# A change to a kernel

A Trainium2 kernel in Tile for eight cores. Each change is traced through the code before it is run; then its result is given, and at the end why.

## The inputs

From the reference program:

~~~python
D_MODEL = 1024
BATCH = 1
SEQ = 1024
DEPTH = 1
MEM_LEN = 256
EPS = 1e-6
SSD_HEADS = 16
SSD_HEAD_DIM = 64
SSD_INNER = SSD_HEADS * SSD_HEAD_DIM
SSD_GROUPS = 2
SSD_STATE = 128
SSD_CONV = 4
SSD_CHUNK = 128
SSD_CONV_DIM = SSD_INNER + 2 * SSD_GROUPS * SSD_STATE
DT_MIN = 0.001
DT_MAX = 0.1
GMLP_GROUPS = 8
GMLP_INNER = 1024
GMLP_GROUP_DIM = GMLP_INNER // GMLP_GROUPS
GMLP_CHUNK = 128
XA_HEADS = 4
XA_HEAD_DIM = 256
XA_INNER = XA_HEADS * XA_HEAD_DIM
N_BRANCH = 3
BRANCH_WIDTH = 1024
IN_DIM = SSD_INNER + SSD_CONV_DIM + SSD_HEADS + 2 * GMLP_INNER + XA_INNER + N_BRANCH * D_MODEL
PEER_HEADS = 8
PEER_N_KEYS = 128
PEER_N_EXPERTS = PEER_N_KEYS * PEER_N_KEYS
PEER_QUERY_DIM = 256
PEER_HALF = PEER_QUERY_DIM // 2
PEER_TOPK = 16
PEER_TOKEN_BLOCK = 128
kernel_name = 'hybrid_ssd_gmlp_memxattn_peer'
_first_inputs = setup_float32
_narrow_inputs = setup_float32
~~~

The reference program's inputs, by name, type and shape, before any split over the cores:

~~~text
x: bfloat16 [1, 1024, 1024]
mem: bfloat16 [1, 256, 1024]
ln_mix: bfloat16 [1, 1024]
w_in: bfloat16 [1, 1024, 8720]
conv_w: bfloat16 [1, 4, 1536]
conv_b: bfloat16 [1, 1536]
dt_bias: bfloat16 [1, 16]
a_log: bfloat16 [1, 16]
d_skip: bfloat16 [1, 16]
ssd_norm: bfloat16 [1, 1024]
gmlp_norm: bfloat16 [1, 1024]
w_spatial: bfloat16 [1, 8, 128, 128]
b_spatial: bfloat16 [1, 8, 128]
ln_mem: bfloat16 [1, 1024]
w_mem_kv: bfloat16 [1, 1024, 2048]
w_branch: bfloat16 [1, 3, 1024, 1024]
w_out: bfloat16 [1, 1024, 1024]
ln_ffn: bfloat16 [1, 1024]
w_peer_q: bfloat16 [1, 1024, 2048]
peer_keys: bfloat16 [1, 8, 2, 128, 128]
peer_u: bfloat16 [1, 16384, 1024]
peer_v: bfloat16 [1, 16384, 1024]
ln_final: bfloat16 [1024]
~~~

## The kernel

This version passes the check below.

~~~python
import concourse.bass as bass
from concourse import mybir
from concourse.kernels.custom_comms.mesh import (
    tile_mesh_allgather_device,
    tile_mesh_alltoall_device,
)
F32 = mybir.dt.float32
BF = mybir.dt.bfloat16
FH = mybir.dt.float16
I32 = mybir.dt.int32
AF = mybir.ActivationFunctionType
ALU = mybir.AluOpType
AX = mybir.AxisListType
CORES = ("core_a", "core_b", "hbm")
GROUPS = [list(range(8))]
P = 128
EPS = 1e-6
NEG = -3.0e38
def input_shard_spec():
    return {
        "peer_u": (None, CORES, None),
        "peer_v": (None, CORES, None),
        "w_spatial": (None, CORES, None, None),
        "b_spatial": (None, CORES, None),
        "ssd_norm": (None, CORES),
        "gmlp_norm": (None, CORES),
        "dt_bias": (None, CORES),
        "a_log": (None, CORES),
        "d_skip": (None, CORES),
    }
def row_bc(dram_row, parts, n):
    return dram_row.rearrange("(o n) -> o n", o=1).to_broadcast([parts, n])
def kernel(tc, ins, outs):
    nc = tc.nc
    out = outs[0]
    pid = nc.partition_id()
    grp = pid // 4
    head = pid // 2
    par = pid % 2
    def pool(name, side, bufs=1, **kw):
        return tc.sbuf_pool(name=name, bufs=bufs, side=side, **kw)
    x_d = ins["x"][0]
    w_d = ins["w_in"][0]
    cm = pool("const", "left")
    const = cm.__enter__()
    psm = tc.psum_pool(name="ps", bufs=1)
    psum = psm.__enter__()
    def pbank(dtype=F32, tag="mm", bufs=6):
        n = 512 if dtype in (F32, I32) else 1024
        return psum.tile([P, n], dtype, name="pb", tag=tag, bufs=bufs)
    ident_f = const.tile([P, P], F32, name="ident_f")
    nc.gpsimd.memset(ident_f[:], 1.0)
    nc.gpsimd.affine_select(out=ident_f[:], in_=ident_f[:], compare_op=ALU.is_equal, fill=0.0,
                            base=0, pattern=[[-1, P]], channel_multiplier=1)
    ident_h = const.tile([P, P], FH, name="ident_h")
    nc.vector.tensor_copy(ident_h[:], ident_f[:])
    ident_b = const.tile([P, P], BF, name="ident_b")
    nc.vector.tensor_copy(ident_b[:], ident_f[:])
    triu = const.tile([P, P], F32, name="triu")
    nc.gpsimd.memset(triu[:], 1.0)
    nc.gpsimd.affine_select(out=triu[:], in_=triu[:], compare_op=ALU.is_ge, fill=0.0,
                            base=0, pattern=[[1, P]], channel_multiplier=-1)
    iota_i = const.tile([P, P], I32, name="iota_i")
    nc.gpsimd.iota(iota_i[:], pattern=[[1, P]], base=0, channel_multiplier=0)
    iota_b = const.tile([P, P], BF, name="iota_b")
    nc.vector.tensor_copy(iota_b[:], iota_i[:])
    ones_b = const.tile([P, P], BF, name="ones_b")
    nc.vector.memset(ones_b[:], 1.0)
    ones_f = const.tile([P, P], F32, name="ones_f")
    nc.vector.memset(ones_f[:], 1.0)
    mhalf = const.tile([P, 16], F32, name="mhalf")
    nc.vector.memset(mhalf[:], -0.5)
    def rstd_of(dst, ssq, n, inv):
        nc.gpsimd.tensor_scalar(dst, ssq, inv, EPS, op0=ALU.mult, op1=ALU.add)
        nc.gpsimd.tensor_tensor(dst, dst, mhalf[:, :n], op=ALU.pow)
    wbm = pool("wb", "right")
    wbp = wbm.__enter__()
    sndm = pool("snd", "right")
    snd = sndm.__enter__()
    am = pool("phA", "left")
    pa = am.__enter__()
    nm_ = pool("norm", "right")
    pn = nm_.__enter__()
    lng = pn.tile([P, 1024], BF, name="lng")
    nc.scalar.dma_start(out=lng[:], in_=row_bc(ins["ln_mix"][0], P, 1024))
    xt = []
    for r in range(8):
        t = pn.tile([P, 1024], BF, name="xt", tag="xt", bufs=4)
        nc.sync.dma_start(out=t[:], in_=x_d[r * P:(r + 1) * P, :])
        xt.append(t)
    wk = w_d.rearrange("(k p) n -> p k n", p=P)
    def wload(name, col, n):
        t = pa.tile([P, 8, n], BF, name=name)
        nc.sync.dma_start(out=t[:], in_=wk[:, :, bass.ds(col, n)])
        return t
    w_x = wload("w_x", 1024 + pid * 128, 128)
    w_B = wload("w_B", 2048 + grp * 128, 128)
    w_C = wload("w_C", 2304 + grp * 128, 128)
    w_dt = wload("w_dt", 2560 + pid * 2, 2)
    w_v = wload("w_v", 3600 + pid * 128, 128)
    w_z = wload("w_z", pid * 128, 128)
    w_u = wload("w_u", 2576 + pid * 128, 128)
    mem_t = pn.tile([P, 2, 1024], BF, name="mem_t")
    nc.sync.dma_start(out=mem_t[:], in_=ins["mem"][0].rearrange("(r p) d -> p r d", p=P))
    lnm = pn.tile([P, 1024], BF, name="lnm")
    nc.sync.dma_start(out=lnm[:], in_=row_bc(ins["ln_mem"][0], P, 1024))
    wkv_d = ins["w_mem_kv"][0].rearrange("(k p) n -> p k n", p=P)
    w_k = pa.tile([P, 8, 256], BF, name="w_k")
    nc.sync.dma_start(out=w_k[:], in_=wkv_d[:, :, bass.ds(head * 256, 256)])
    w_vv = pa.tile([P, 8, 256], BF, name="w_vv")
    nc.sync.dma_start(out=w_vv[:], in_=wkv_d[:, :, bass.ds(1024 + head * 256, 256)])
    w_q = wload("w_q", 4624 + head * 256, 256)
    w_g = pa.tile([P, 8, 3, 128], BF, name="w_g")
    for n in range(3):
        nc.sync.dma_start(out=w_g[:, :, n, :], in_=wk[:, :, bass.ds(5648 + n * 1024 + pid * 128, 128)])
    cw = pa.tile([P, 3, 4], BF, name="cw")
    cbv = pa.tile([P, 3], BF, name="cbv")
    for i, off in enumerate((pid * 128, 1024 + grp * 128, 1280 + grp * 128)):
        nc.gpsimd.dma_start(out=cw[:, i, :], in_=ins["conv_w"][0].rearrange("k c -> c k")[bass.ds(off, 128), :])
        nc.gpsimd.dma_start(out=cbv[:, i:i + 1], in_=ins["conv_b"][0].rearrange("(c o) -> c o", o=1)[bass.ds(off, 128), :])
    cwf = pa.tile([P, 3, 4], F32, name="cwf")
    nc.vector.tensor_copy(cwf[:], cw[:])
    cbf = pa.tile([P, 3], F32, name="cbf")
    nc.vector.tensor_copy(cbf[:], cbv[:])
    dtb = pa.tile([P, 2], BF, name="dtb")
    nc.gpsimd.dma_start(out=dtb[:], in_=row_bc(ins["dt_bias"][0], P, 2))
    alg = pa.tile([P, 2], BF, name="alg")
    nc.gpsimd.dma_start(out=alg[:], in_=row_bc(ins["a_log"][0], P, 2))
    dsk = pa.tile([P, 1], BF, name="dsk")
    for h in range(2):
        nc.gpsimd.dma_start(out=dsk[h * 64:(h + 1) * 64, :], in_=row_bc(ins["d_skip"][0][h:h + 1], 64, 1))
    dskf = pa.tile([P, 1], F32, name="dskf")
    nc.vector.tensor_copy(dskf[:], dsk[:])
    sng = pa.tile([P, 1], BF, name="sng")
    nc.gpsimd.dma_start(out=sng[:], in_=ins["ssd_norm"][0].rearrange("(c o) -> c o", o=1))
    sngf = pa.tile([P, 1], F32, name="sngf")
    nc.vector.tensor_copy(sngf[:], sng[:])
    gmg = pa.tile([P, P], BF, name="gmg")
    nc.gpsimd.dma_start(out=gmg[:], in_=row_bc(ins["gmlp_norm"][0], P, P))
    bsp = pa.tile([1, P], BF, name="bsp")
    nc.gpsimd.dma_start(out=bsp[:], in_=ins["b_spatial"][0])
    wsp = pa.tile([P, P], BF, name="wsp")
    nc.gpsimd.dma_start(out=wsp[:], in_=ins["w_spatial"][0, 0])
    wb = wbp.tile([P, 2, 8, 1024], BF, name="wb")
    def wb_load(dst, n):
        for k in range(0, 8, 4):
            nc.sync.dma_start(out=dst[:, k:k + 4, :],
                              in_=ins["w_branch"][0, n].rearrange("(k p) d -> p k d", p=P)[:, k:k + 4, :])
    for n in range(2):
        wb_load(wb[:, n], n)
    send = snd.tile([P, 8, 388], BF, name="send")
    gsend = snd.tile([P, 8, 384], FH, name="gsend")
    nc.vector.memset(send[:, :, 384:388], 0.0)
    hT = pa.tile([P, 8, 1024], FH, name="hT")
    memT = pa.tile([P, 8, 256], FH, name="memT")
    def norm_T(src, gain, dstT, col, alt):
        junk = pn.tile([P, 1024], BF, name="junk", tag="junk", bufs=2)
        ssq = pn.tile([P, 1], F32, name="ssq", tag="ssq", bufs=4)
        if alt:
            nc.scalar.activation(junk[:], src, AF.Square, accum_out=ssq[:])
        else:
            nc.vector.tensor_tensor_reduce(junk[:], src, src, 1.0, 0.0, ALU.mult, ALU.add, ssq[:])
        rs = pn.tile([P, 1], F32, name="rs", tag="rs", bufs=4)
        rstd_of(rs[:], ssq[:], 1, 1.0 / 1024)
        xh = pn.tile([P, 1024], FH, name="xh", tag="xh", bufs=2)
        nc.vector.tensor_scalar(xh[:], src, rs[:], None, op0=ALU.mult)
        xg = pn.tile([P, 1024], FH, name="xg", tag="xg", bufs=2)
        nc.vector.tensor_mul(xg[:], xh[:], gain)
        pt = pbank(FH)
        for k in range(8):
            nc.tensor.transpose(pt[:, k * P:(k + 1) * P], xg[:, k * P:(k + 1) * P], ident_h[:])
        nc.scalar.copy(dstT[:, :, col:col + P], pt[:].rearrange("p (k t) -> p k t", k=8))
    for r in range(8):
        norm_T(xt[r][:], lng[:], hT, r * P, r % 2)
    for r in range(2):
        norm_T(mem_t[:, r, :], lnm[:], memT, r * P, r % 2)
    nm_.__exit__(None, None, None)
    p2m = pool("phA2", "right", reuse_waits="tile")
    pa2 = p2m.__enter__()
    recv = pa2.tile([P, 8, 388], BF, name="recv")
    grecv = pa2.tile([P, 8, 384], FH, name="grecv")
    def projT(w, c0, n, rhs, evac):
        for t2 in range(2):
            ps = pbank()
            for k in range(8):
                nc.tensor.matmul(ps[:n, :], lhsT=w[:, k, c0:c0 + n], rhs=rhs[:, k, t2 * 512:(t2 + 1) * 512],
                                 start=(k == 0), stop=(k == 7))
            evac(t2, ps)
    xbc = []
    for i, w in enumerate((w_x, w_B, w_C)):
        pre = pa.tile([P, 1028], FH, name="pre%d" % i)
        nc.vector.memset(pre[:, 0:4], 0.0)
        def ev(t2, ps, pre=pre):
            nc.scalar.copy(pre[:, 4 + t2 * 512: 4 + (t2 + 1) * 512], ps[:])
        projT(w, 0, P, hT, ev)
        dg = pa.tile([P, 4, P], FH, name="dg", tag="dg", bufs=2)
        for k in range(4):
            nc.vector.tensor_scalar(dg[:, k, :], ident_h[:], cwf[:, i, k:k + 1], None, op0=ALU.mult)
        o = pa.tile([P, 1024], BF, name="xbc%d" % i)
        for t2 in range(2):
            ps = pbank()
            for k in range(4):
                nc.tensor.matmul(ps[:], lhsT=dg[:, k, :], rhs=pre[:, t2 * 512 + k + 1: t2 * 512 + k + 513],
                                 start=(k == 0), stop=(k == 3))
            nc.scalar.activation(o[:, t2 * 512:(t2 + 1) * 512], ps[:], AF.Silu, bias=cbf[:, i:i + 1])
        xbc.append(o)
    xT, BT, CT = xbc
    psd = pbank()
    for r in range(8):
        for k in range(8):
            nc.tensor.matmul(psd[:, r * 2:r * 2 + 2], lhsT=hT[:, k, r * P:(r + 1) * P], rhs=w_dt[:, k, :],
                             start=(k == 0), stop=(k == 7))
    dtv = pa.tile([P, 8, 2], F32, name="dtv")
    nc.vector.tensor_add(dtv[:], psd[:, 0:16].rearrange("p (r h) -> p r h", h=2),
                         dtb[:].unsqueeze(1).to_broadcast([P, 8, 2]))
    sp1 = pa.tile([P, 8, 2], F32, name="sp1")
    nc.scalar.activation(sp1[:], dtv[:], AF.Abs)
    nc.scalar.activation(sp1[:], sp1[:], AF.Exp, scale=-1.0)
    nc.scalar.activation(sp1[:], sp1[:], AF.Ln, bias=1.0)
    nc.vector.scalar_tensor_tensor(dtv[:], dtv[:], 0.0, sp1[:], op0=ALU.max, op1=ALU.add)
    aex = pa.tile([P, 2], F32, name="aex")
    nc.scalar.activation(aex[:], alg[:], AF.Exp)
    adt = pa.tile([P, 8, 2], F32, name="adt")
    nc.vector.scalar_tensor_tensor(adt[:], dtv[:], -1.0, aex[:].unsqueeze(1).to_broadcast([P, 8, 2]),
                                   op0=ALU.mult, op1=ALU.mult)
    psc = pbank()
    nc.tensor.matmul(psc[:, 0:16], lhsT=triu[:], rhs=adt[:].rearrange("p r h -> p (r h)"), start=True, stop=True)
    acs = pa.tile([P, 8, 2], F32, name="acs")
    nc.vector.tensor_copy(acs[:], psc[:, 0:16].rearrange("p (r h) -> p r h", h=2))
    tra = pa.tile([P, 2, 8, P], F32, name="tra", tag="big8", bufs=3)
    for h in range(2):
        for r in range(8):
            nc.vector.tensor_scalar(tra[:, h, r, :], triu[:], adt[:, r, h:h + 1], None, op0=ALU.mult)
    seg = pa.tile([P, 2, 8, P], F32, name="seg", tag="big8", bufs=3)
    Eb = pa.tile([P, 2, 8, P], F32, name="Eb", tag="big8", bufs=3)
    alast = pa.tile([P, 8, 2], F32, name="alast")
    for h in range(2):
        for r4 in range(2):
            ps = pbank()
            nc.tensor.matmul(ps[:], lhsT=ones_f[:], rhs=tra[:, h, r4 * 4:(r4 + 1) * 4, :].rearrange("p r t -> p (r t)"),
                             start=True, stop=True)
            pv = ps[:].rearrange("p (r t) -> p r t", t=P)
            for rr in range(4):
                r = r4 * 4 + rr
                nc.vector.tensor_scalar(seg[:, h, r, :], pv[:, rr, :], acs[:, r, h:h + 1], 0.0,
                                        op0=ALU.subtract, op1=ALU.min)
            nc.scalar.activation(Eb[:, h, r4 * 4:(r4 + 1) * 4, :], pv, AF.Exp)
            nc.vector.tensor_copy(alast[:, r4 * 4:(r4 + 1) * 4, h], pv[:, :, P - 1])
    segE = pa.tile([P, 2, 8, P], BF, name="segE")
    for h in range(2):
        nc.scalar.activation(segE[:, h], seg[:, h], AF.Exp)
    dec = pa.tile([P, 8, 2], F32, name="dec")
    nc.vector.tensor_sub(dec[:], alast[:], acs[:])
    nc.scalar.activation(dec[:], dec[:], AF.Exp)
    ptx = pbank(BF)
    for r in range(8):
        nc.tensor.transpose(ptx[:, r * P:(r + 1) * P], xT[:, r * P:(r + 1) * P], ident_b[:])
    xdt = pa.tile([P, 16, 64], BF, name="xdt")
    nc.vector.tensor_mul(xdt[:], ptx[:].rearrange("p (a b) -> p a b", b=64),
                         dtv[:].rearrange("p r h -> p (r h)").unsqueeze(2).to_broadcast([P, 16, 64]))
    xdd = pa.tile([P, 16, 64], BF, name="xdd")
    nc.gpsimd.tensor_tensor(xdd[:], xdt[:], dec[:].rearrange("p r h -> p (r h)").unsqueeze(2).to_broadcast([P, 16, 64]),
                            op=ALU.mult)
    ptb = pbank(BF)
    for r in range(8):
        nc.tensor.transpose(ptb[:, r * P:(r + 1) * P], BT[:, r * P:(r + 1) * P], ident_b[:])
    Btok = pa.tile([P, 8, P], BF, name="Btok")
    nc.scalar.copy(Btok[:], ptb[:].rearrange("p (r n) -> p r n", n=P))
    S = pa.tile([P, 8, P], F32, name="S")
    Sb = pa.tile([P, 8, P], BF, name="Sb")
    for r4 in range(2):
        ps = pbank()
        for rr in range(4):
            r = r4 * 4 + rr
            if r == 7:
                continue
            nc.tensor.matmul(ps[:, rr * P:(rr + 1) * P], lhsT=Btok[:, r, :],
                             rhs=xdd[:, 2 * r:2 * r + 2, :].rearrange("p a b -> p (a b)"), start=True, stop=True)
        for rr in range(4):
            r = r4 * 4 + rr
            if r == 7:
                continue
            if r == 0:
                nc.vector.tensor_copy(S[:, 1, :], ps[:, 0:P])
            else:
                for h in range(2):
                    nc.vector.scalar_tensor_tensor(
                        S[:, r + 1, h * 64:(h + 1) * 64], S[:, r, h * 64:(h + 1) * 64], Eb[:, h, r, P - 1:P],
                        ps[:, rr * P + h * 64: rr * P + (h + 1) * 64], op0=ALU.mult, op1=ALU.add)
            nc.gpsimd.tensor_copy(Sb[:, r + 1, :], S[:, r + 1, :])
    cbm = pa.tile([P, 8, P], BF, name="cbm")
    for r4 in range(2):
        ps = pbank()
        for rr in range(4):
            r = r4 * 4 + rr
            nc.tensor.matmul(ps[:, rr * P:(rr + 1) * P], lhsT=BT[:, r * P:(r + 1) * P], rhs=CT[:, r * P:(r + 1) * P],
                             start=True, stop=True)
        nc.vector.tensor_mul(cbm[:, r4 * 4:(r4 + 1) * 4, :], ps[:].rearrange("p (r t) -> p r t", t=P),
                             triu[:].unsqueeze(1).to_broadcast([P, 4, P]))
    MT = segE
    Cs = pa.tile([P, 2, 8, P], BF, name="Cs")
    for h in range(2):
        nc.vector.tensor_mul(MT[:, h], segE[:, h], cbm[:])
        nc.vector.tensor_mul(Cs[:, h], Eb[:, h], CT[:].rearrange("p (r t) -> p r t", t=P))
    zs = pa.tile([P, 1024], F32, name="zs")
    def evz(t2, ps):
        nc.scalar.activation(zs[:, t2 * 512:(t2 + 1) * 512], ps[:], AF.Silu)
    projT(w_z, 0, P, hT, evz)
    y2 = pa.tile([P, 1024], F32, name="y2")
    y3 = pa.tile([P, 1024], BF, name="y3")
    for r4 in range(2):
        ps = pbank()
        for rr in range(4):
            r = r4 * 4 + rr
            for h in range(2):
                o = ps[h * 64:(h + 1) * 64, rr * P:(rr + 1) * P]
                nc.tensor.matmul(o, lhsT=xdt[:, 2 * r + h, :], rhs=MT[:, h, r, :], start=True, stop=(r == 0))
                if r > 0:
                    nc.tensor.matmul(o, lhsT=Sb[:, r, h * 64:(h + 1) * 64], rhs=Cs[:, h, r, :], start=False, stop=True)
        sl = slice(r4 * 512, (r4 + 1) * 512)
        nc.vector.scalar_tensor_tensor(y2[:, sl], xT[:, sl], dskf[:], ps[:], op0=ALU.mult, op1=ALU.add)
        nc.vector.scalar_tensor_tensor(send[:, r4 * 4:(r4 + 1) * 4, 0:P], y2[:, sl].rearrange("p (r t) -> p r t", t=P),
                                       sngf[:], zs[:, sl].rearrange("p (r t) -> p r t", t=P), op0=ALU.mult, op1=ALU.mult)
        nc.gpsimd.tensor_tensor(y3[:, sl], y2[:, sl], zs[:, sl], op=ALU.mult)
    sq3 = pa.tile([P, 1024], BF, name="sq3", tag="sq")
    nc.scalar.activation(sq3[:], y3[:], AF.Square)
    pss = pbank()
    for r in range(8):
        nc.tensor.matmul(pss[:, r:r + 1], lhsT=sq3[:, r * P:(r + 1) * P], rhs=ones_b[:, 0:1], start=True, stop=True)
    nc.vector.tensor_copy(send[:, :, 384], pss[:, 0:8])
    nc.vector.tensor_sub(send[:, :, 385], pss[:, 0:8], send[:, :, 384])
    vg = pa.tile([P, 8, P], FH, name="vg")
    for r4 in range(2):
        ps = pbank()
        for rr in range(4):
            r = r4 * 4 + rr
            for k in range(8):
                nc.tensor.matmul(ps[:, rr * P:(rr + 1) * P], lhsT=hT[:, k, r * P:(r + 1) * P], rhs=w_v[:, k, :],
                                 start=(k == 0), stop=(k == 7))
        nc.scalar.activation(vg[:, r4 * 4:(r4 + 1) * 4, :], ps[:].rearrange("p (r t) -> p r t", t=P), AF.Gelu_apprx_tanh)
    vsq = pa.tile([P, 8, P], BF, name="vsq", tag="sq")
    nc.vector.tensor_mul(vsq[:], vg[:], vg[:])
    vss = pa.tile([P, 8], F32, name="vss")
    nc.vector.reduce_sum(vss[:], vsq[:], axis=AX.X)
    vall = pa.tile([P, 8, 8], F32, name="vall")
    tile_mesh_allgather_device(tc, vall[:], vss[:], "R p f -> S p R f", replica_groups=GROUPS)
    vsum = pa.tile([P, 8], F32, name="vsum")
    nc.vector.reduce_sum(vsum[:], vall[:].rearrange("p c r -> p r c"), axis=AX.X)
    vrs = pa.tile([P, 8], F32, name="vrs")
    rstd_of(vrs[:], vsum[:], 8, 1.0 / 1024)
    vn = pa.tile([P, 8, P], FH, name="vn")
    for r in range(8):
        nc.vector.scalar_tensor_tensor(vn[:, r, :], vg[:, r, :], vrs[:, r:r + 1], gmg[:], op0=ALU.mult, op1=ALU.mult)
    uT = pa.tile([P, 1024], BF, name="uT")
    def evu(t2, ps):
        nc.scalar.activation(uT[:, t2 * 512:(t2 + 1) * 512], ps[:], AF.Gelu_apprx_tanh)
    projT(w_u, 0, P, hT, evu)
    ptw = pbank(BF)
    nc.tensor.transpose(ptw[:, 0:P], wsp[:], ident_b[:])
    wsT = pa.tile([P, P], BF, name="wsT")
    nc.vector.tensor_mul(wsT[:], ptw[:, 0:P], triu[:])
    for r4 in range(2):
        ps = pbank()
        for rr in range(4):
            r = r4 * 4 + rr
            nc.tensor.matmul(ps[:, rr * P:(rr + 1) * P], lhsT=vn[:, r, :], rhs=wsT[:], start=True, stop=False)
            nc.tensor.matmul(ps[:, rr * P:(rr + 1) * P], lhsT=ones_b[0:1, :], rhs=bsp[:], start=False, stop=True)
        nc.vector.tensor_mul(send[:, r4 * 4:(r4 + 1) * 4, P:2 * P], ps[:].rearrange("p (r t) -> p r t", t=P),
                             uT[:, r4 * 512:(r4 + 1) * 512].rearrange("p (r t) -> p r t", t=P))
    KT = pa.tile([P, 2, 256], FH, name="KT")
    ps = pbank()
    for d in range(2):
        for k in range(8):
            nc.tensor.matmul(ps[:, d * 256:(d + 1) * 256], lhsT=w_k[:, k, d * P:(d + 1) * P], rhs=memT[:, k, :],
                             start=(k == 0), stop=(k == 7))
    nc.scalar.copy(KT[:], ps[:].rearrange("p (d m) -> p d m", d=2))
    Vm = pa.tile([P, 2, 256], BF, name="Vm")
    ps = pbank()
    for m in range(2):
        for k in range(8):
            nc.tensor.matmul(ps[:, m * 256:(m + 1) * 256], lhsT=memT[:, k, m * P:(m + 1) * P], rhs=w_vv[:, k, :],
                             start=(k == 0), stop=(k == 7))
    nc.scalar.copy(Vm[:], ps[:].rearrange("p (d m) -> p d m", d=2))
    hTq = pa.tile([P, 8, 8, 64], FH, name="hTq", tag="big8", bufs=3)
    nc.sync.dma_start(out=hTq[:].rearrange("p k r t -> p (k r) t"),
                      in_=hT[:].rearrange("p k (r t) -> p (k r) t", t=P)[:, :, bass.ds(par * 64, 64)])
    qT = pa2.tile([P, 2, 512], FH, name="qT")
    for d in range(2):
        ps = pbank()
        for k in range(8):
            nc.tensor.matmul(ps[:], lhsT=w_q[:, k, d * P:(d + 1) * P], rhs=hTq[:, k].rearrange("p r t -> p (r t)"),
                             start=(k == 0), stop=(k == 7))
        nc.scalar.copy(qT[:, d, :], ps[:])
    ea = pa2.tile([P, 4, 256], BF, name="ea")
    pa_n = pa2.tile([P, 4, 256], BF, name="pa_n")
    nmx = pa.tile([P, 4], F32, name="nmx")
    sm = pa.tile([P, 4], F32, name="sm")
    for j2 in range(2):
        ps = pbank()
        for jj in range(2):
            j = j2 * 2 + jj
            for d in range(2):
                nc.tensor.matmul(ps[:, jj * 256:(jj + 1) * 256], lhsT=qT[:, d, j * P:(j + 1) * P], rhs=KT[:, d, :],
                                 start=(d == 0), stop=(d == 1))
        pv = ps[:].rearrange("p (j m) -> p j m", j=2)
        nc.vector.reduce_max(nmx[:, j2 * 2:j2 * 2 + 2], pv, axis=AX.X)
        nc.vector.tensor_scalar(nmx[:, j2 * 2:j2 * 2 + 2], nmx[:, j2 * 2:j2 * 2 + 2], -1.0 / 16, None, op0=ALU.mult)
        for jj in range(2):
            j = j2 * 2 + jj
            nc.scalar.activation(ea[:, j, :], pv[:, jj, :], AF.Exp, bias=nmx[:, j:j + 1], scale=1.0 / 16,
                                 accum_out=sm[:, j:j + 1])
    rsm = pa.tile([P, 4], F32, name="rsm")
    nc.vector.reciprocal(rsm[:], sm[:])
    pT = pa2.tile([P, 2, 4, P], BF, name="pT")
    ptp = pbank(BF)
    for j in range(4):
        nc.vector.tensor_scalar(pa_n[:, j, :], ea[:, j, :], rsm[:, j:j + 1], None, op0=ALU.mult)
        for m in range(2):
            nc.tensor.transpose(ptp[:, m * 512 + j * P: m * 512 + (j + 1) * P], pa_n[:, j, m * P:(m + 1) * P], ident_b[:])
    nc.vector.tensor_copy(pT[:], ptp[:].rearrange("p (m j t) -> p m j t", m=2, t=P))
    for d in range(2):
        ps = pbank()
        for m in range(2):
            nc.tensor.matmul(ps[:], lhsT=Vm[:, m, d * P:(d + 1) * P], rhs=pT[:, m].rearrange("p j t -> p (j t)"),
                             start=(m == 0), stop=(m == 1))
        nc.scalar.copy(send[:, :, 256 + d * 64: 256 + (d + 1) * 64], ps[:].rearrange("p (r t) -> p r t", t=64))
    for r in range(8):
        ps = pbank()
        for k in range(8):
            nc.tensor.matmul(ps[:, 0:384], lhsT=hT[:, k, r * P:(r + 1) * P],
                             rhs=w_g[:, k].rearrange("p n d -> p (n d)"), start=(k == 0), stop=(k == 7))
        nc.scalar.activation(gsend[:, r, :], ps[:, 0:384], AF.Tanh, scale=0.5)
    tile_mesh_alltoall_device(tc, grecv[:], gsend[:], replica_groups=GROUPS)
    tile_mesh_alltoall_device(tc, recv[:], send[:], replica_groups=GROUPS)
    am.__exit__(None, None, None)
    rm = pool("phR", "left")
    pr = rm.__enter__()
    UT = pr.tile([P, 8, 2048], BF, name="UT")
    xnT = pr.tile([P, 8, P], FH, name="xnT")
    x2 = pr.tile([P, 1024], F32, name="x2")
    lnfin = pr.tile([P, 1024], BF, name="lnfin")
    bm = pool("phB", "left")
    pb = bm.__enter__()
    wb2 = pb.tile([P, 8, 1024], BF, name="wb2")
    wb_load(wb2[:], 2)
    wo = pb.tile([P, 8, 1024], BF, name="wo")
    nc.sync.dma_start(out=wo[:], in_=ins["w_out"][0].rearrange("(k p) d -> p k d", p=P))
    wpq = pb.tile([P, 8, 2048], BF, name="wpq")
    for k in range(0, 8, 4):
        nc.sync.dma_start(out=wpq[:, k:k + 4, :],
                          in_=ins["w_peer_q"][0].rearrange("(k p) d -> p k d", p=P)[:, k:k + 4, :])
    xown = pb.tile([P, 1024], BF, name="xown")
    nc.sync.dma_start(out=xown[:], in_=x_d[bass.ds(pid * P, P), :])
    lnf = pb.tile([P, 1024], BF, name="lnf")
    nc.sync.dma_start(out=lnf[:], in_=row_bc(ins["ln_ffn"][0], P, 1024))
    nc.sync.dma_start(out=lnfin[:], in_=row_bc(ins["ln_final"], P, 1024))
    ud = ins["peer_u"][0].rearrange("(e p) d -> p e d", p=P)
    for e in range(16):
        ur = pb.tile([P, 1024], BF, name="ur", tag="ur", bufs=3)
        nc.sync.dma_start(out=ur[:], in_=ud[:, e, :])
        pt = pbank(BF)
        for k in range(8):
            nc.tensor.transpose(pt[:, k * P:(k + 1) * P], ur[:, k * P:(k + 1) * P], ident_b[:])
        if e % 2:
            nc.scalar.copy(UT[:, :, e * P:(e + 1) * P], pt[:].rearrange("p (k t) -> p k t", k=8))
        else:
            nc.vector.tensor_copy(UT[:, :, e * P:(e + 1) * P], pt[:].rearrange("p (k t) -> p k t", k=8))
    keysT = pb.tile([P, 16, P], BF, name="keysT")
    for a in range(2):
        kr = pb.tile([P, 8, P], BF, name="kr", tag="ur", bufs=3)
        nc.sync.dma_start(out=kr[:], in_=ins["peer_keys"][0].rearrange("h i k d -> k (h i) d")[:, a * 8:(a + 1) * 8, :])
        pt = pbank(BF)
        for k in range(8):
            nc.tensor.transpose(pt[:, k * P:(k + 1) * P], kr[:, k, :], ident_b[:])
        nc.scalar.copy(keysT[:, a * 8:(a + 1) * 8, :], pt[:].rearrange("p (k t) -> p k t", k=8))
    nc.vector.tensor_scalar(grecv[:], grecv[:], 1.0, None, op0=ALU.add)
    ssum = pb.tile([P, 1], F32, name="ssum")
    nc.vector.reduce_sum(ssum[:], recv[:, :, 384:386], axis=AX.XY)
    rs0 = pb.tile([P, 1], F32, name="rs0")
    rstd_of(rs0[:], ssum[:], 1, 1.0 / 1024)
    ymc = pb.tile([P, 4, 2, 2, 64], BF, name="ymc", tag="xn")
    for s in range(2):
        nc.vector.tensor_copy(ymc[:, :, :, s, :],
                              recv[:].rearrange("p (h s) f -> p h s f", s=2)[:, :, s, 256:384]
                              .rearrange("p h (d t) -> p h d t", d=2))
    mg = pb.tile([P, 3, 1024], BF, name="mg")
    for c2 in range(2):
        for n in range(3):
            ps = pbank()
            for k in range(8):
                if n < 2:
                    lhs = recv[:, k, n * P:(n + 1) * P]
                else:
                    lhs = ymc[:, k // 2, k % 2].rearrange("p s t -> p (s t)")
                nc.tensor.matmul(ps[:], lhsT=lhs, rhs=(wb[:, n] if n < 2 else wb2)[:, k, c2 * 512:(c2 + 1) * 512],
                                 start=(k == 0), stop=(k == 7))
            gv = grecv[:, c2 * 4:(c2 + 1) * 4, n * P:(n + 1) * P]
            ov = mg[:, n, c2 * 512:(c2 + 1) * 512].rearrange("p (c d) -> p c d", d=P)
            pv = ps[:].rearrange("p (c d) -> p c d", d=P)
            if n == 0:
                nc.vector.scalar_tensor_tensor(ov, pv, rs0[:], gv, op0=ALU.mult, op1=ALU.mult)
            else:
                nc.vector.tensor_mul(ov, pv, gv)
    mT = pb.tile([P, 8, P], BF, name="mT")
    for c2 in range(2):
        ps = pbank()
        for kk in range(4):
            k = c2 * 4 + kk
            for n in range(3):
                nc.tensor.matmul(ps[:, kk * P:(kk + 1) * P], lhsT=mg[:, n, k * P:(k + 1) * P], rhs=ident_b[:],
                                 start=(n == 0), stop=(n == 2))
        nc.scalar.activation(mT[:, c2 * 4:(c2 + 1) * 4, :], ps[:].rearrange("p (k t) -> p k t", t=P), AF.Copy, scale=0.5)
    for c2 in range(2):
        ps = pbank()
        for k in range(8):
            nc.tensor.matmul(ps[:], lhsT=mT[:, k, :], rhs=wo[:, k, c2 * 512:(c2 + 1) * 512], start=(k == 0), stop=(k == 7))
        nc.vector.tensor_add(x2[:, c2 * 512:(c2 + 1) * 512], ps[:], xown[:, c2 * 512:(c2 + 1) * 512])
    ss2 = pb.tile([P, 1], F32, name="ss2")
    nc.scalar.activation(mg[:, 0], x2[:], AF.Square, accum_out=ss2[:])
    rs2 = pb.tile([P, 1], F32, name="rs2")
    rstd_of(rs2[:], ss2[:], 1, 1.0 / 1024)
    xn = pb.tile([P, 1024], FH, name="xn", tag="xn")
    nc.vector.scalar_tensor_tensor(xn[:], x2[:], rs2[:], lnf[:], op0=ALU.mult, op1=ALU.mult)
    pt = pbank(FH)
    for k in range(8):
        nc.tensor.transpose(pt[:, k * P:(k + 1) * P], xn[:, k * P:(k + 1) * P], ident_h[:])
    nc.vector.tensor_copy(xnT[:], pt[:].rearrange("p (k t) -> p k t", k=8))
    pq = pb.tile([P, 16, P], FH, name="pq")
    for a in range(4):
        ps = pbank()
        for b in range(4):
            hi = a * 4 + b
            for k in range(8):
                nc.tensor.matmul(ps[:, b * P:(b + 1) * P], lhsT=wpq[:, k, hi * P:(hi + 1) * P], rhs=xnT[:, k, :],
                                 start=(k == 0), stop=(k == 7))
        nc.scalar.copy(pq[:, a * 4:(a + 1) * 4, :], ps[:].rearrange("p (b t) -> p b t", t=P))
    sc = pr.tile([P, 16, P], I32, name="sc")
    for a in range(4):
        ps = pbank()
        for b in range(4):
            hi = a * 4 + b
            nc.tensor.matmul(ps[:, b * P:(b + 1) * P], lhsT=pq[:, hi, :], rhs=keysT[:, hi, :], start=True, stop=True)
        nc.vector.scalar_tensor_tensor(sc[:, a * 4:(a + 1) * 4, :], ps[:].bitcast(I32).rearrange("p (b k) -> p b k", k=P),
                                       -128, iota_i[:].unsqueeze(1).to_broadcast([P, 4, P]),
                                       op0=ALU.bitwise_and, op1=ALU.bitwise_or)
    bm.__exit__(None, None, None)
    p2m.__exit__(None, None, None)
    sndm.__exit__(None, None, None)
    wbm.__exit__(None, None, None)
    gm = pool("phG", "right", reuse_waits="tile")
    pg = gm.__enter__()
    em = pool("phE", "left", reuse_waits="tile")
    pe = pee = em.__enter__()
    xall = pe.tile([P, 8, 8, P], FH, name="xall")
    A = pe.tile([P, 16, 1024], BF, name="A")
    tile_mesh_allgather_device(tc, xall[:], xnT[:], "R p k t -> S p R k t", replica_groups=GROUPS)
    km = pool("phK", "left", reuse_waits="tile")
    pb = km.__enter__()
    for e in range(16):
        for t2 in range(2):
            ps = pbank(tag="act", bufs=2)
            for k in range(8):
                nc.tensor.matmul(ps[:], lhsT=UT[:, k, e * P:(e + 1) * P],
                                 rhs=xall[:, t2 * 4:(t2 + 1) * 4, k, :],
                                 start=(k == 0), stop=(k == 7))
            nc.scalar.activation(A[:, e, t2 * 512:(t2 + 1) * 512], ps[:], AF.Gelu_apprx_tanh)
    tv = pb.tile([P, 8, 2, 16], F32, name="tv")
    for hi in range(16):
        h, i = hi // 2, hi % 2
        src = sc[:, hi, :].bitcast(F32)
        nc.vector.max(tv[:, h, i, 0:8], src)
        s2 = pb.tile([P, P], F32, name="s2", tag="s2", bufs=2)
        nc.vector.match_replace(out=s2[:], in_to_replace=tv[:, h, i, 0:8], in_values=src, imm_value=NEG)
        nc.vector.max(tv[:, h, i, 8:16], s2[:])
    tvi = tv[:].bitcast(I32)
    c0 = pb.tile([P, 8, 16], I32, name="c0")
    c0b = pb.tile([P, 8, 16], I32, name="c0b")
    c1 = pb.tile([P, 8, 16], I32, name="c1")
    nc.vector.tensor_scalar(c0[:], tvi[:, :, 0, :], 64, 25, op0=ALU.bitwise_and, op1=ALU.logical_shift_left)
    nc.vector.tensor_scalar(c0b[:], tvi[:, :, 0, :], 63, 23, op0=ALU.bitwise_and, op1=ALU.logical_shift_left)
    nc.vector.scalar_tensor_tensor(c0[:], c0[:], 1 << 29, c0b[:], op0=ALU.bitwise_or, op1=ALU.bitwise_or)
    nc.vector.tensor_scalar(c1[:], tvi[:, :, 1, :], 127, 16, op0=ALU.bitwise_and, op1=ALU.logical_shift_left)
    runs = []
    pos = 0
    for a in range(8):
        n = 16 // (a + 1)
        runs.append((pos, a, n))
        pos += n
    cand = pb.tile([P, 8, 50], F32, name="cand")
    ccode = pb.tile([P, 8, 50], I32, name="ccode")
    for p0, a, n in runs:
        nc.vector.tensor_add(cand[:, :, p0:p0 + n], tv[:, :, 1, 0:n], tv[:, :, 0, a:a + 1].to_broadcast([P, 8, n]))
        nc.vector.tensor_tensor(ccode[:, :, p0:p0 + n], c1[:, :, 0:n], c0[:, :, a:a + 1].to_broadcast([P, 8, n]),
                                op=ALU.bitwise_or)
    nc.vector.tensor_add(cand[:, :, 42:50], tv[:, :, 0, 8:16], tv[:, :, 1, 0:1].to_broadcast([P, 8, 8]))
    nc.vector.tensor_tensor(ccode[:, :, 42:50], c0[:, :, 8:16], c1[:, :, 0:1].to_broadcast([P, 8, 8]), op=ALU.bitwise_or)
    ex = pb.tile([P, 8, 50], F32, name="ex")
    nc.vector.tensor_sub(ex[:], cand[:], cand[:, :, 0:1].to_broadcast([P, 8, 50]))
    nc.scalar.activation(ex[:], ex[:], AF.Exp)
    m8 = pb.tile([P, 8, 16], F32, name="m8")
    cnd2 = pb.tile([P, 8, 50], F32, name="cnd2")
    for h in range(8):
        nc.vector.max(m8[:, h, 0:8], cand[:, h, :])
        nc.vector.match_replace(out=cnd2[:, h, :], in_to_replace=m8[:, h, 0:8], in_values=cand[:, h, :], imm_value=NEG)
        nc.vector.max(m8[:, h, 8:16], cnd2[:, h, :])
        nc.vector.match_replace(out=cnd2[:, h, :], in_to_replace=m8[:, h, 8:16], in_values=cnd2[:, h, :], imm_value=NEG)
    gt = pb.tile([P, 8, 50], F32, name="gt")
    nc.vector.scalar_tensor_tensor(gt[:], cnd2[:], -1.0e38, ex[:], op0=ALU.is_lt, op1=ALU.mult)
    Z = pb.tile([P, 8], F32, name="Z")
    nc.vector.reduce_sum(Z[:], gt[:], axis=AX.X)
    nc.vector.reciprocal(Z[:], Z[:])
    nc.vector.tensor_mul(gt[:], gt[:], Z[:].unsqueeze(2).to_broadcast([P, 8, 50]))
    key = pb.tile([P, 8, 50], I32, name="key")
    nc.vector.scalar_tensor_tensor(key[:], gt[:].bitcast(I32), 14, ccode[:], op0=ALU.logical_shift_right, op1=ALU.bitwise_or)
    nm = pb.tile([P, 8, 50], F32, name="nm")
    nc.vector.tensor_scalar(nm[:], cnd2[:], -1.0e38, -1.0e30, op0=ALU.is_ge, op1=ALU.mult)
    nc.vector.tensor_add(nm[:], nm[:], key[:].bitcast(F32))
    kk16 = pb.tile([P, 8, 16], F32, name="kk16")
    for h in range(8):
        nc.vector.max(kk16[:, h, 0:8], nm[:, h, :])
        nc.vector.match_replace(out=cnd2[:, h, :], in_to_replace=kk16[:, h, 0:8], in_values=nm[:, h, :], imm_value=NEG)
        nc.vector.max(kk16[:, h, 8:16], cnd2[:, h, :])
    ptk = pbank()
    nc.tensor.transpose(ptk[:, 0:P], kk16[:].rearrange("p h k -> p (h k)"), ident_f[:])
    kT = pb.tile([P, P], I32, name="kT")
    nc.vector.tensor_copy(kT[:], ptk[:, 0:P].bitcast(I32))
    gT = pb.tile([P, P], I32, name="gT")
    nc.vector.tensor_scalar(gT[:], kT[:], 0xFFFF, 14, op0=ALU.bitwise_and, op1=ALU.logical_shift_left)
    i1 = pb.tile([P, P], I32, name="i1")
    nc.vector.tensor_scalar(i1[:], kT[:], 16, 127, op0=ALU.logical_shift_right, op1=ALU.bitwise_and)
    i1f = pb.tile([P, P], F32, name="i1f")
    nc.vector.tensor_copy(i1f[:], i1[:])
    i0 = pb.tile([P, P], I32, name="i0")
    i0h = pb.tile([P, P], I32, name="i0h")
    nc.vector.tensor_scalar(i0[:], kT[:], 23, 63, op0=ALU.logical_shift_right, op1=ALU.bitwise_and)
    nc.vector.tensor_scalar(i0h[:], kT[:], 25, 64, op0=ALU.logical_shift_right, op1=ALU.bitwise_and)
    nc.vector.tensor_tensor(i0[:], i0[:], i0h[:], op=ALU.bitwise_or)
    i0f = pb.tile([P, P], F32, name="i0f")
    nc.vector.tensor_copy(i0f[:], i0[:])
    Gr = pg.tile([P, 8, 16, P], BF, name="Gr")
    Gs = pg.tile([P, 8, 16, P], BF, name="Gs")
    gTf = gT[:].bitcast(F32)
    for t4 in range(32):
        ps = pbank()
        for tt in range(4):
            t = t4 * 4 + tt
            o1 = pb.tile([P, P], BF, name="o1", tag="o1", bufs=8)
            nc.vector.tensor_scalar(o1[:], iota_b[:], i1f[:, t:t + 1], None, op0=ALU.is_equal)
            o0 = pb.tile([P, P], BF, name="o0", tag="o0", bufs=8)
            nc.vector.tensor_scalar(o0[:], iota_b[:], i0f[:, t:t + 1], gTf[:, t:t + 1], op0=ALU.is_equal, op1=ALU.mult)
            nc.tensor.matmul(ps[:, tt * P:(tt + 1) * P], lhsT=o1[:], rhs=o0[:], start=True, stop=True)
        nc.scalar.copy(Gs[:, :, :, t4 * 4:(t4 + 1) * 4].rearrange("p c i t -> p (c i) t"),
                       ps[:].rearrange("p (t i) -> p i t", t=4))
    tile_mesh_alltoall_device(tc, Gr[:].rearrange("p c i t -> p c (i t)"), Gs[:].rearrange("p c i t -> p c (i t)"),
                              replica_groups=GROUPS)
    km.__exit__(None, None, None)
    vm = pool("phV", "left", reuse_waits="tile")
    pe = vm.__enter__()
    V = pe.tile([P, 16, 1024], BF, name="V")
    for e in range(0, 16, 4):
        nc.sync.dma_start(out=V[:, e:e + 4, :], in_=ins["peer_v"][0].rearrange("(e p) d -> p e d", p=P)[:, e:e + 4, :])
    for r in range(8):
        nc.vector.tensor_mul(Gr[:, r], Gr[:, r], A[:, :, r * P:(r + 1) * P])
    ysr = pg.tile([P, 4, 8, 512], BF, name="ysr", tag="Gs")
    ys = ysr[:, 0:2]
    yr = ysr[:, 2:4]
    x3 = pe.tile([P, 1024], F32, name="x3")
    for c2 in range(2):
        for r in range(8):
            ps = pbank()
            for e in range(16):
                nc.tensor.matmul(ps[:], lhsT=Gr[:, r, e, :], rhs=V[:, e, c2 * 512:(c2 + 1) * 512],
                                 start=(e == 0), stop=(e == 15))
            if r % 2:
                nc.scalar.copy(ys[:, c2, r, :], ps[:])
            else:
                nc.vector.tensor_copy(ys[:, c2, r, :], ps[:])
        tile_mesh_alltoall_device(tc, yr[:, c2], ys[:, c2], replica_groups=GROUPS)
    for c2 in range(2):
        ps = pbank()
        for r in range(8):
            nc.tensor.matmul(ps[:], lhsT=ident_b[:], rhs=yr[:, c2, r, :], start=(r == 0), stop=(r == 7))
        nc.vector.tensor_add(x3[:, c2 * 512:(c2 + 1) * 512], ps[:], x2[:, c2 * 512:(c2 + 1) * 512])
    jk3 = pe.tile([P, 1024], BF, name="jk3")
    ss3 = pe.tile([P, 1], F32, name="ss3")
    nc.scalar.activation(jk3[:], x3[:], AF.Square, accum_out=ss3[:])
    rs3 = pe.tile([P, 1], F32, name="rs3")
    rstd_of(rs3[:], ss3[:], 1, 1.0 / 1024)
    fo = pe.tile([P, 1024], BF, name="fo")
    nc.vector.scalar_tensor_tensor(fo[:], x3[:], rs3[:], lnfin[:], op0=ALU.mult, op1=ALU.mult)
    fall = pee.tile([P, 8, 1024], BF, name="fall", tag="A")
    tile_mesh_allgather_device(tc, fall[:], fo[:], "R p f -> S p R f", replica_groups=GROUPS)
    nc.sync.dma_start(out=out[0].rearrange("(r p) d -> p r d", p=P), in_=fall[:])
    vm.__exit__(None, None, None)
    em.__exit__(None, None, None)
    gm.__exit__(None, None, None)
    rm.__exit__(None, None, None)
    psm.__exit__(None, None, None)
    cm.__exit__(None, None, None)
~~~

## The check

Each version is built for the chip and then run in the instruction-level simulator with its race detector on. The run must end, and the outputs must be finite and agree with the reference within bounds. A version can fail by a data race, a semaphore race, a deadlock, NaN or inf, wrong values, a read of memory that it has not written, or a refusal by the build. The simulator fills memory that was never written with NaN and refuses most reads of bytes that still belong to an earlier tile. Tile gives a tile its slot at its first write; tiles of one tag take their slots in the order in which the code first writes them, while other ready work may be reordered; a deadlock over slots is found when the kernel is built.

## Change 1, to the kernel above

~~~diff
--- before.py
+++ after.py
@@ -62,8 +62,6 @@
                             base=0, pattern=[[1, P]], channel_multiplier=-1)
     iota_i = const.tile([P, P], I32, name="iota_i")
     nc.gpsimd.iota(iota_i[:], pattern=[[1, P]], base=0, channel_multiplier=0)
-    iota_b = const.tile([P, P], BF, name="iota_b")
-    nc.vector.tensor_copy(iota_b[:], iota_i[:])
     ones_b = const.tile([P, P], BF, name="ones_b")
     nc.vector.memset(ones_b[:], 1.0)
     ones_f = const.tile([P, P], F32, name="ones_f")
@@ -435,7 +433,11 @@
     am.__exit__(None, None, None)
     rm = pool("phR", "left")
     pr = rm.__enter__()
-    UT = pr.tile([P, 8, 2048], BF, name="UT")
+    iota4 = pr.tile([P, P, 4], BF, name="iota4")
+    nc.vector.tensor_copy(iota4[:], iota_i[:].unsqueeze(2).to_broadcast([P, P, 4]))
+    def uv_tile(name):
+        return pr.tile([P, 1024], BF, name=name, tag="uv", bufs=16)
+    UT = []
     xnT = pr.tile([P, 8, P], FH, name="xnT")
     x2 = pr.tile([P, 1024], F32, name="x2")
     lnfin = pr.tile([P, 1024], BF, name="lnfin")
@@ -461,10 +463,12 @@
         pt = pbank(BF)
         for k in range(8):
             nc.tensor.transpose(pt[:, k * P:(k + 1) * P], ur[:, k * P:(k + 1) * P], ident_b[:])
+        ut = uv_tile("ut")
         if e % 2:
-            nc.scalar.copy(UT[:, :, e * P:(e + 1) * P], pt[:].rearrange("p (k t) -> p k t", k=8))
+            nc.scalar.copy(ut[:], pt[:])
         else:
-            nc.vector.tensor_copy(UT[:, :, e * P:(e + 1) * P], pt[:].rearrange("p (k t) -> p k t", k=8))
+            nc.vector.tensor_copy(ut[:], pt[:])
+        UT.append(ut)
     keysT = pb.tile([P, 16, P], BF, name="keysT")
     for a in range(2):
         kr = pb.tile([P, 8, P], BF, name="kr", tag="ur", bufs=3)
@@ -556,14 +560,25 @@
     tile_mesh_allgather_device(tc, xall[:], xnT[:], "R p k t -> S p R k t", replica_groups=GROUPS)
     km = pool("phK", "left", reuse_waits="tile")
     pb = km.__enter__()
-    for e in range(16):
-        for t2 in range(2):
-            ps = pbank(tag="act", bufs=2)
-            for k in range(8):
-                nc.tensor.matmul(ps[:], lhsT=UT[:, k, e * P:(e + 1) * P],
-                                 rhs=xall[:, t2 * 4:(t2 + 1) * 4, k, :],
-                                 start=(k == 0), stop=(k == 7))
-            nc.scalar.activation(A[:, e, t2 * 512:(t2 + 1) * 512], ps[:], AF.Gelu_apprx_tanh)
+    V = []
+    vd = ins["peer_v"][0].rearrange("(e p) d -> p e d", p=P)
+    def act_half(e, t2):
+        ps = pbank(tag="act", bufs=2)
+        for k in range(8):
+            nc.tensor.matmul(ps[:], lhsT=UT[e][:, k * P:(k + 1) * P],
+                             rhs=xall[:, t2 * 4:(t2 + 1) * 4, k, :],
+                             start=(k == 0), stop=(k == 7))
+        nc.scalar.activation(A[:, e, t2 * 512:(t2 + 1) * 512], ps[:], AF.Gelu_apprx_tanh)
+        if t2 == 1:
+            v = uv_tile("v")
+            nc.sync.dma_start(out=v[:], in_=vd[:, e, :])
+            V.append(v)
+    halves = [(e, t2) for e in range(16) for t2 in range(2)]
+    def act_run(n):
+        for _ in range(n):
+            if halves:
+                act_half(*halves.pop(0))
+    act_run(4)
     tv = pb.tile([P, 8, 2, 16], F32, name="tv")
     for hi in range(16):
         h, i = hi // 2, hi % 2
@@ -597,6 +612,7 @@
     ex = pb.tile([P, 8, 50], F32, name="ex")
     nc.vector.tensor_sub(ex[:], cand[:], cand[:, :, 0:1].to_broadcast([P, 8, 50]))
     nc.scalar.activation(ex[:], ex[:], AF.Exp)
+    act_run(6)
     m8 = pb.tile([P, 8, 16], F32, name="m8")
     cnd2 = pb.tile([P, 8, 50], F32, name="cnd2")
     for h in range(8):
@@ -628,37 +644,43 @@
     nc.vector.tensor_scalar(gT[:], kT[:], 0xFFFF, 14, op0=ALU.bitwise_and, op1=ALU.logical_shift_left)
     i1 = pb.tile([P, P], I32, name="i1")
     nc.vector.tensor_scalar(i1[:], kT[:], 16, 127, op0=ALU.logical_shift_right, op1=ALU.bitwise_and)
-    i1f = pb.tile([P, P], F32, name="i1f")
+    i1f = pb.tile([P, P], BF, name="i1f")
     nc.vector.tensor_copy(i1f[:], i1[:])
     i0 = pb.tile([P, P], I32, name="i0")
     i0h = pb.tile([P, P], I32, name="i0h")
     nc.vector.tensor_scalar(i0[:], kT[:], 23, 63, op0=ALU.logical_shift_right, op1=ALU.bitwise_and)
     nc.vector.tensor_scalar(i0h[:], kT[:], 25, 64, op0=ALU.logical_shift_right, op1=ALU.bitwise_and)
     nc.vector.tensor_tensor(i0[:], i0[:], i0h[:], op=ALU.bitwise_or)
-    i0f = pb.tile([P, P], F32, name="i0f")
+    i0f = pb.tile([P, P], BF, name="i0f")
     nc.vector.tensor_copy(i0f[:], i0[:])
     Gr = pg.tile([P, 8, 16, P], BF, name="Gr")
     Gs = pg.tile([P, 8, 16, P], BF, name="Gs")
-    gTf = gT[:].bitcast(F32)
-    for t4 in range(32):
-        ps = pbank()
-        for tt in range(4):
-            t = t4 * 4 + tt
-            o1 = pb.tile([P, P], BF, name="o1", tag="o1", bufs=8)
-            nc.vector.tensor_scalar(o1[:], iota_b[:], i1f[:, t:t + 1], None, op0=ALU.is_equal)
-            o0 = pb.tile([P, P], BF, name="o0", tag="o0", bufs=8)
-            nc.vector.tensor_scalar(o0[:], iota_b[:], i0f[:, t:t + 1], gTf[:, t:t + 1], op0=ALU.is_equal, op1=ALU.mult)
-            nc.tensor.matmul(ps[:, tt * P:(tt + 1) * P], lhsT=o1[:], rhs=o0[:], start=True, stop=True)
-        nc.scalar.copy(Gs[:, :, :, t4 * 4:(t4 + 1) * 4].rearrange("p c i t -> p (c i) t"),
-                       ps[:].rearrange("p (t i) -> p i t", t=4))
+    gTb = pb.tile([P, P], BF, name="gTb")
+    nc.vector.tensor_copy(gTb[:], gT[:].bitcast(F32))
+    iota_bc = iota4[:].unsqueeze(1).to_broadcast([P, 4, P, 4])
+    def tok_bc(src, g):
+        return src[:, g * 16:(g + 1) * 16].rearrange("p (g t) -> p g t", t=4).unsqueeze(2).to_broadcast([P, 4, P, 4])
+    for g in range(8):
+        o1 = pb.tile([P, 4, P, 4], BF, name="o1", tag="o1", bufs=2)
+        nc.vector.tensor_tensor(o1[:], iota_bc, tok_bc(i1f, g), op=ALU.is_equal)
+        o0 = pb.tile([P, 4, P, 4], BF, name="o0", tag="o0", bufs=2)
+        nc.vector.tensor_tensor(o0[:], iota_bc, tok_bc(i0f, g), op=ALU.is_equal)
+        nc.vector.tensor_tensor(o0[:], o0[:], tok_bc(gTb, g), op=ALU.mult)
+        for q in range(4):
+            ps = pbank()
+            for tt in range(4):
+                nc.tensor.matmul(ps[:, tt * P:(tt + 1) * P], lhsT=o1[:, q, :, tt], rhs=o0[:, q, :, tt],
+                                 start=True, stop=True)
+            t0 = g * 16 + q * 4
+            nc.scalar.copy(Gs[:, :, :, t0:t0 + 4].rearrange("p c i t -> p (c i) t"),
+                           ps[:].rearrange("p (t i) -> p i t", t=4))
+        act_run(1)
     tile_mesh_alltoall_device(tc, Gr[:].rearrange("p c i t -> p c (i t)"), Gs[:].rearrange("p c i t -> p c (i t)"),
                               replica_groups=GROUPS)
+    act_run(32)
     km.__exit__(None, None, None)
     vm = pool("phV", "left", reuse_waits="tile")
     pe = vm.__enter__()
-    V = pe.tile([P, 16, 1024], BF, name="V")
-    for e in range(0, 16, 4):
-        nc.sync.dma_start(out=V[:, e:e + 4, :], in_=ins["peer_v"][0].rearrange("(e p) d -> p e d", p=P)[:, e:e + 4, :])
     for r in range(8):
         nc.vector.tensor_mul(Gr[:, r], Gr[:, r], A[:, :, r * P:(r + 1) * P])
     ysr = pg.tile([P, 4, 8, 512], BF, name="ysr", tag="Gs")
@@ -669,7 +691,7 @@
         for r in range(8):
             ps = pbank()
             for e in range(16):
-                nc.tensor.matmul(ps[:], lhsT=Gr[:, r, e, :], rhs=V[:, e, c2 * 512:(c2 + 1) * 512],
+                nc.tensor.matmul(ps[:], lhsT=Gr[:, r, e, :], rhs=V[e][:, c2 * 512:(c2 + 1) * 512],
                                  start=(e == 0), stop=(e == 15))
             if r % 2:
                 nc.scalar.copy(ys[:, c2, r, :], ps[:])
~~~

### Trace

1. Hunks in order.
- Const: `iota_b` (256 B per partition) goes; `iota_i` stays.
- Pool `phR`: `iota4` [P,128,4] BF is added and written by VectorE. `UT` (one 32 KiB tile) becomes 16 tiles of tag `uv`, 2 KiB each.
- Evacuation of the `peer_u` transposes: from `UT[:, :, e*P...]` to `ut[:]`.
- Activation block: split into `act_half(e, t2)`, PSUM tag `act` (2 bufs). After `t2 == 1` a tile `v` of tag `uv` is loaded on the sync queue.
- `act_run(6)` is placed after `ex`.
- Routing: `i1f`, `i0f` become BF, `gTb` is new, and `o1`, `o0` become [P,4,128,4] with bufs=2. Matmul operands are strided.
- `act_run(32)` follows the all-to-all; the `V` tile and its loads leave `phV`.
- The final matmul reads `V[e]`.

2. Do the new one-hots index the same token? `tok_bc(i1f, g)` takes columns 16g..16g+15 as (4,4) and inserts a broadcast 128. So `o1[p,q,j,tt]` = (j == i1[p, 16g+4q+tt]).
- First: g=0, q=0, tt=0 is token 0. Middle: g=3, q=2, tt=1 is token 57, and `t0` = 56 with tt=1 agrees. Last: g=7, q=3, tt=3 is token 127.
- Each `ps` holds four 128-column blocks, 2 KiB of fp32, one bank. `Gs[..., t0:t0 + 4]` receives `(t i) -> i t`, so the indices agree.

3. Are the values kept? Integers 0..127 are exact in BF, so `is_equal` is exact. The gate was formerly multiplied by 1 or 0 in fp32 and rounded into BF `o0`; now `gTb` rounds first and the product by 1 or 0 is exact. The result is the same number.

4. Are the operands legal? The VectorE operands have three free dims, (4,128,4), some with step 0. The Trainium skill's page on DVE operands and state gives `tensor_tensor` three 3-D patterns, and partitions are counted apart, so three free dims fit. All inputs are in SBUF and start at partition 0, so the two-quadrant hang does not arise. `lhsT=o1[:, q, :, tt]` steps 4 elements along the row from a 2-byte-aligned start, a legal SBUF read for TensorE. The in-place `o0` multiply reads and writes identical patterns, and its second input is a separate tile.

5. Does `ut` carry the layout that `act_half` reads? `pt` is [P,1024] BF with block k at columns 128k. `ut[:]` copies it flat, and `UT[e][:, k * P:(k + 1) * P]` is block k. For e=0, 7 and 15 this equals the old `UT[:, k, e*P:(e+1)*P]`.

6. Are all halves run, and is `V` full? 4 + 6 + 8×1 = 18, leaving 14 for `act_run(32)`, guarded by `if halves`. The eighteenth half is (8,1); the rest run to (15,1). `V` gets one entry for each e, 16 in all, before `V[e]` is read. `A` is fully written before `nc.vector.tensor_mul(Gr[:, r], ...)`.

7. Can the `uv` slots deadlock? First writes run ut0..ut15, then v0..v15. `v0` needs a slot that ut0 gives up after half (0,1); its matmuls read only `UT[0]` and `xall`, both earlier. The same holds at e=8 and e=15. The `v` tiles live until the last matmuls, but no seventeenth `v` asks for a slot. On the sync queue, what the printed code puts behind the `v` loads is the final output, which needs them anyway. The body of the collective is not printed. No cycle appears in the printed lines.

8. PSUM: `mm` 6 and `act` 2 make eight banks, as before. An `act` bank is filled by PE and drained by the ACT Gelu of the same half, so two live halves suffice. `o1`/`o0` at two bufs: group g=2 waits for group 0's 16 matmuls, which are earlier on PE.

9. Does `iota4` have its writer and a valid slot? It is copied from `iota_i`, a const tile still live. `phR` opens after `am.__exit__`, so it reuses phA bytes under Tile's release waits. The reads in the g loop come while `phR` is open.

10. Does phase B still have space? `phR` grows by 1024 B, const shrinks by 256 B, and all of `phB` and the right-side pools are open together until `bm.__exit__`. Bytes per partition, with each tile padded to 32 B:
- const: 512+256+256+512+512+256+512+64 = 2880.
- phR: iota4 1024, uv 32768, xnT 2048, x2 4096, lnfin 2048, sc 8192 = 50176.
- phB: wb2 16384, wo 16384, wpq 32768, xown 2048, lnf 2048, ur 6144, keysT 4096, tag xn 2048, mg 6144, mT 2048, pq 4096, and four [P,1] tiles at 32 each, 128: total 94336.
- wb 32768; snd 6208+6144 = 12352; phA2: recv 6208, grecv 6144, qT, ea, pa_n, pT 2048 each = 20544.
- Left 147392, right 65664: total 213056.

11. What is the limit? The Trainium skill's SBUF page gives 224 KiB active less 16 KiB of descriptor scratch: 229376 − 16384 = 212992. The new total is over by 64 B. The old one was 213056 − 1024 + 256 = 212288, which fits with 704 B to spare.

12. Is that limit consistent with the passing code's other peak? Phase A, old: const 3136, phA 135488, right 32768 + 12352 + norm 28928 = 74048. The total is 212672, below 212992 by 320 B. So the passing code fits at both peaks, and the figure is not contradicted. One doubt remains: the page says about 208 KiB, and without padding the four [P,1] tiles would take 16 B instead of 128, giving 212944, which fits by 48 B.

13. Could a pool already be closed at that point? `bm.__exit__`, `p2m.__exit__`, `sndm.__exit__` and `wbm.__exit__` come in that order after `sc`, so none leaves early. `sc` is in `phR`, not `phB`, and is counted there.

14. Phase G: const 2880 + phR 50176 + phE 49152 + phG 65536 = 167744, and `phK` with `o1`/`o0` at 16384 stays near 34 KiB. That is clear of the limit.

15. Weighing: data layout, values, slot order and operand forms all close. The one finding is phase B, where the 1 KiB `iota4` outgrows the 704 B of slack plus the 256 B returned by `iota_b`. It would be met at allocation, before anything runs. The forecast is a build refusal for lack of SBUF space, with moderate confidence since the excess is only 64 B. Should it fit, the riskiest access is the `v` load into a `UT` slot, closed by Tile's release after half (e,1).

Verdict before the run: the build refuses it (chance of passing: 37 in 100).

### Result

The version was refused by the build.

~~~text
ValueError: Not enough space for pool "phB" with 92.125 kb per partition, max_allocated=0 in MemoryType.SB. There was 91.90625 kb per partition left
Pool allocated at kernel.py:500
~~~

## Trying a fix

Steps 10 and 15 found it: `phB` asks for 92.125 kb, exactly their 94336 bytes, with 91.90625 kb (94112) left. The shortfall is 224 bytes, not 64. `iota4` needs no space in `phR`; only the one-hot loop reads it, so `phK` should hold it.

~~~diff
--- before.py
+++ after.py
@@ -434,6 +434,4 @@
     rm = pool("phR", "left")
     pr = rm.__enter__()
-    iota4 = pr.tile([P, P, 4], BF, name="iota4")
-    nc.vector.tensor_copy(iota4[:], iota_i[:].unsqueeze(2).to_broadcast([P, P, 4]))
     def uv_tile(name):
         return pr.tile([P, 1024], BF, name=name, tag="uv", bufs=16)
@@ -658,4 +656,6 @@
     gTb = pb.tile([P, P], BF, name="gTb")
     nc.vector.tensor_copy(gTb[:], gT[:].bitcast(F32))
+    iota4 = pb.tile([P, P, 4], BF, name="iota4")
+    nc.vector.tensor_copy(iota4[:], iota_i[:].unsqueeze(2).to_broadcast([P, P, 4]))
     iota_bc = iota4[:].unsqueeze(1).to_broadcast([P, 4, P, 4])
     def tok_bc(src, g):
~~~

Removing 1024 bytes from `phR` leaves 95136 for the 94336 of `phB`, 800 to spare. With `iota4`, `phK` takes 36576 bytes, and that phase totals 203296, under the 212832 implied by the message. `iota_i` is still live at the copy, and `phK` closes after the last read. The remaining risk is a fault in the reordered `uv` tiles or strided operands that the refusal hid; steps 4 and 7 speak against it. Chance of passing: 86 in 100.

The patched version passed the check.

The pass confirms that the patched version fits, and that slots, values and strided operands hold in the check; it was not run on a chip. It does not measure the 36576, 203296 or 212832 bytes, which are counts. The patch cures the fault and keeps every part of the change. It gives up only the early copy into `iota4`, which can no longer be made before `phK` has its space.

## Why change 1 failed

The rule comes from the message: a pool must fit in the space left when it is allocated, beside every pool still open. What protected these lines before was slack. The `uv` tiles keep the 32768 B of `UT`, so the change adds 1024 − 256 = 768 B against the passing kernel's 544 B. The implied total lies 160 B under 212992 B, which the printed code does not explain.

On a chip. The build refuses this version, so no program exists and nothing reaches a chip.

The trace in hindsight. The forecast was right, for the right cause. Steps 10 and 11 decided it, by adding phase B in bytes.

Step 11, "The new total is over by 64 B": the shortfall is 224 B. Step 11, "fits with 704 B to spare": 544 B. Step 15 repeats "the 704 B of slack" and "the excess is only 64 B"; 544 + 256 = 800 B against 1024 B.

Step 12's doubt about the [P,1] tiles is settled: the size asked for includes the padded 128 B. Its "which fits by 48 B" is false as well: without that padding `phB` would take 94224 B, still 112 B over the 94112 B left. Its phase A total of 212672 B leaves 160 B under the implied 212832 B. Step 7 left the unprinted collective body open; the patched version passed with the slot order of step 7 and the operand forms of step 4 unchanged.

To carry over. When a change moves or adds a tile in a long-lived pool, add up every pool open at each later pool allocation, in padded bytes, and set the net growth against the slack of the fullest phase in which that pool is open, not of the phase that uses the tile.
